# A change to a kernel

A Trainium2 kernel in raw Bass. Each change is traced through the code before it is run; then its result is given, and at the end why.

## The inputs

From the reference program:

~~~python
D_MODEL = 2048
BATCH = 1
SEQ = 256
DEPTH = 2
N_META = 16
HEAD_DIM = 64
SSM_WIDTH = D_MODEL // 2
SSM_GROUP = 16
SSM_GROUPS = SSM_WIDTH // SSM_GROUP
SSM_STATE = 64
FOX_WIDTH = D_MODEL // 4
FOX_HEADS = FOX_WIDTH // HEAD_DIM
DSA_WIDTH = D_MODEL - SSM_WIDTH - FOX_WIDTH
DSA_HEADS = DSA_WIDTH // HEAD_DIM
KV_RANK = D_MODEL // 16
IDX_HEADS = 16
IDX_DIM = 64
TOPK_MAX = 256
ROPE_THETA = 500000.0
ROT_DIM = HEAD_DIM // 4
D_FF = 11 * D_MODEL // 4
CONV_WIDTH = 3
Q_BLOCK = 128
LN_EPS = 1e-5
RMS_EPS = 1e-6
NEG_INF = -1e30
DT_MIN = 0.001
DT_MAX = 0.1
ALPHA = (2.0 * DEPTH) ** 0.25
BETA = (8.0 * DEPTH) ** -0.25
IN_SPLITS = (SSM_WIDTH, FOX_WIDTH, FOX_WIDTH, FOX_WIDTH, FOX_HEADS, DSA_WIDTH, KV_RANK,
             IDX_HEADS * IDX_DIM, IDX_DIM, IDX_HEADS)
IN_WIDTH = sum(IN_SPLITS)
SPLIT_POINTS = tuple(int(s) for s in np.cumsum(IN_SPLITS)[:-1])
GROUP_SPLIT_POINTS = (SSM_WIDTH, SSM_WIDTH + FOX_WIDTH)
kernel_name = 'hybrid_s5_fox_dsa_trunk'
~~~

The reference program's inputs, by name, type and shape:

~~~text
x: float32 [1, 256, 2048]
meta_tokens: float32 [16, 2048]
ln_in_g: float32 [2048]
ln_in_b: float32 [2048]
w_in: float32 [2, 2048, 4312]
ssm_lam_re: float32 [2, 64, 64]
ssm_lam_im: float32 [2, 64, 64]
ssm_log_dt: float32 [2, 64]
ssm_b_re: float32 [2, 64, 64, 16]
ssm_b_im: float32 [2, 64, 64, 16]
ssm_c_re: float32 [2, 64, 16, 64]
ssm_c_im: float32 [2, 64, 16, 64]
ssm_d: float32 [2, 1024]
ssm_glu_w: float32 [2, 1024, 1024]
ssm_glu_b: float32 [2, 1024]
fox_f_bias: float32 [2, 8]
kv_norm_g: float32 [2, 128]
w_kv_up: float32 [2, 128, 1024]
mix_norm_g: float32 [2, 2048]
w_out: float32 [2, 2048, 2048]
ln1_g: float32 [2, 2048]
ln1_b: float32 [2, 2048]
w_up: float32 [2, 2048, 11264]
conv_w: float32 [2, 3, 11264]
conv_b: float32 [2, 11264]
w_down: float32 [2, 5632, 2048]
ln2_g: float32 [2, 2048]
ln2_b: float32 [2, 2048]
~~~

## The kernel

This version passes the check below. Parts that the changes do not touch are left out, as marked.

~~~python
from contextlib import ExitStack
import concourse.bass as bass
import numpy as np
from concourse import mybir
F32 = mybir.dt.float32
F32R = mybir.dt.float32r
ALU = mybir.AluOpType
ACT = mybir.ActivationFunctionType
AX_X = mybir.AxisListType.X
P = 128
D_MODEL, SEQ, N_META, DEPTH = 2048, 256, 16, 2
NT = SEQ + N_META
HEAD = 64
# ... lines 14 to 18 left out
D_FF = 11 * D_MODEL // 4
ALPHA = (2.0 * DEPTH) ** 0.25
# ... lines 21 to 24 left out
SCALE = HEAD ** -0.5
TWO_PI_LOW = 6.283185
ROUND = 12582912.0
DT = D_MODEL // P
FT = D_FF // P
UT = SSM_W // P
ST = SSM_W // GROUP * STATE // P
MASK_T = 96
QT = [(s, min(MASK_T, NT - s)) for s in range(0, NT, MASK_T)]
NQ = len(QT)
KB = 4
SLOTS = 4
PHASES = {"in": (15, DT // KB, 1), "glu": (4, UT // KB, 4), "late": (2, DT // KB, 2), "gated": (8, UT // KB, 4),
# ... lines 38 to 42 left out
def first_block(layer, phase):
    names = list(PHASES)
    return layer * BLOCKS_PER_LAYER + sum(PHASES[n][0] * PHASES[n][1] for n in names[:names.index(phase)])
def first_group(layer, phase):
    names = list(PHASES)
    return layer * GROUPS_PER_LAYER + sum(PHASES[n][0] for n in names[:names.index(phase)])
def first_split(layer, phase):
    return layer * SPLIT_PER_LAYER + sum(PHASES[n][0] * PHASES[n][1] for n in SPLIT[:SPLIT.index(phase)])
def first_low(layer, phase):
    mine = ("in",) if phase == "in" else ("late", "gated", "fox", "out", "up", "down")
    size = {p: PHASES[p][0] * PHASES[p][1] for p in mine}
    return layer * sum(size.values()) + sum(size[p] for p in mine[:mine.index(phase)])
U0, CKV, FFIW, IQ0, FK0, FV0, FQ0, DQ0, IK, PADT = 0, 8, 9, 10, 18, 22, 26, 30, 34, 35
CH = 4
NJ = NT // CH
# ... lines 58 to 73 left out
CHUNKS = DT // 2
PIVOT = 3 * DT // 4
LAST_T0 = (N_META - 2, N_META)
UNITS = 2 * HEADS * NQ
S_BANKS = (4, 5, 3)
V_BANKS = (4, 5, 3, 0, 1, 7)
Y_BANKS = (2, 2, 2, 4, 5, 6)
# ... lines 81 to 92 left out
for _name, _cols in (("ln_in_g", DT), ("ln_in_b", DT), ("ln1_g", DEPTH * DT), ("ln1_b", DEPTH * DT),
                     ("ln2_g", DEPTH * DT), ("ln2_b", DEPTH * DT), ("mix_g", DEPTH * DT),
                     ("conv", DEPTH * FT * 8), ("glu_b", DEPTH * UT),
                     ("d_skip", DEPTH * UT), ("kv_g", DEPTH), ("f_bias", DEPTH),
                     ("lam_re", DEPTH * ST), ("lam_im", DEPTH * ST), ("log_dt", DEPTH * ST)):
# ... lines 98 to 102 left out
def hybrid_trunk(nc, x, stream, consts, params, ssm_b, ssm_c, w_kv, out):
    with ExitStack() as ctx:
# ... lines 105 to 108 left out
        def place(name, shape, dt=F32, at=None):
            size = 4 * int(np.prod(shape[1:]))
            where = cursor["at"] if at is None else at
            t = nc.alloc_sbuf_tensor_at(name, shape, dt, offset=where)
            if at is None:
                cursor["at"] += (size + 31) // 32 * 32
            return t, where + (size + 31) // 32 * 32
        h, _ = place("h", [P, DT, NT])
        x_lo, _ = place("x_lo", [P, DT, NT], F32R, at=base)
        raw, _ = place("raw", [P, SLOTS, KB, 2 * P])
        w_hi, _ = place("w_hi", [P, SLOTS, KB, 2 * P], F32R)
        par, _ = place("par", [P, PARAM_COLS])
        ones, _ = place("ones_p", [P, P])
        rstd, _ = place("rstd", [P, NT])
# ... lines 123 to 130 stand in the diff
        cpar, e = place("cpar", [P, 2, 8], at=e)
        w_lo, e = place("w_lo", [P, SLOTS, KB, 2 * P], F32R, at=e)
        w_lo_end = e
        hsum, _ = place("hsum", [P, 2, NT], at=ffn_end)
        assert e <= nc.sbuf_usable_end, (e, nc.sbuf_usable_end)
        end = nc.sbuf_usable_end
        sq_first, _ = place("sq_first", [P, DT, NT], at=high)
        sq_down, e = place("sq_down", [P, DT, NT], at=w_lo_end)
        assert e <= end, (e, end)
        proj, e = place("proj", [P, 36, NT], at=high)
        kv, e = place("kv", [P, 8, NT], at=e)
        y_lo = [place("gated_lo", [P, UT, NT], F32R, at=e)[0], place("attended_lo", [P, UT, NT], F32R, at=high)[0]]
        in_lo = [place("in_lo_a", [P, SLOTS // 2, KB, 2 * P], F32R, at=e)[0]]
        yssm, e = place("yssm", [P, UT, NT], at=e)
        gated_w = [place(f"gated_w{b}", [P, KB, 2 * P], F32R, at=a)[0] for b, a in enumerate(
            (high + 4 * NT * IQ0, high + 4 * NT * IQ0 + 4 * KB * 2 * P, high + 4 * NT * FV0, e))]
# ... lines 147 to 153 left out
        sq_out, _ = place("sq_out", [P, DT, NT], at=mixer_end)
# ... lines 155 to 166 left out
        y_at = (end - DT * NT * 4) // 32 * 32
        assert e <= y_at and w_lo_end <= y_at
        y_hi, e = place("y_hi", [P, DT, NT], F32R, at=y_at)
# ... lines 170 to 174 left out
        more_lo, e = place("in_lo_b", [P, SLOTS // 2, KB, 2 * P], F32R, at=e)
# ... lines 176 to 191 left out
        ps = ctx.enter_context(nc.psum_tensor("ps", [P, 8, 512], F32))
        def const(name, rows=P, cols=None):
            at, n = CONST[name]
            return cst[0:rows, at:at + (cols or n)]
        def rope_tile(r):
            if r < 9:
                return proj[:, IQ0 + r - 1 if r else IK, :]
            return kv[:, r - 9, :] if r < 13 else proj[:, DQ0 + r - 13, :]
# ... lines 200 to 205 left out
        def w_low(phase, slot):
            if phase == "in":
                return in_lo[slot // 2][:, slot % 2, :, :]
            return gated_w[slot][:, :, :] if phase in ("late", "gated", "fox", "out") else w_lo[:, slot, :, :]
        def rope_bank(r):
            return 2 if r >= 12 else 7
        def param(name, at, n=1, rows=P):
            o = PARAM[name][0] + at
            return par[0:rows, o:o + n]
        w_loaded = [sem(f"w_loaded{s}") for s in range(SLOTS)]
        block_used = sem("block_used")
        hi_made, in_lo_made, lo_made = sem("hi_made"), sem("in_lo_made"), sem("lo_made")
        psum_free = sem("psum_free")
# ... lines 219 to 224 left out
        h_made, xhi_made, xlo_made = sem("h_made"), sem("xhi_made"), sem("xlo_made")
        dt_made, freq_made, trig_made, c_made = (sem(n) for n in ("dt_made", "freq_made", "trig_made", "c_made"))
        turns_made, table_made, abs_made, zeroed = (sem(n) for n in ("turns_made", "table_made", "abs_made", "zeroed"))
# ... lines 228 to 243 left out
        yhi_made, ylo_made = sem("yhi_made"), sem("ylo_made")
# ... lines 245 to 250 left out
        def _(sp):
# ... lines 252 to 254 left out
            for b in range(SLOTS):
                sp.dma_start(raw[:, b, :, :], stream[b].rearrange("p (k m) -> p k m", k=KB)).then_inc(w_loaded[b], 16)
            for l in range(DEPTH):
                mixer, gates, ffn = (first_block(l, p) + SLOTS for p in ("in", "glu", "late"))
                end_at = min(first_block(l + 1, "in") + SLOTS, DEPTH * BLOCKS_PER_LAYER)
                for first, last, free, count in ((mixer, gates, in_lo_made, first_low(l, "in")),
                                                 (gates, ffn, block_used, gates - SLOTS),
                                                 (ffn, end_at, lo_made, first_low(l, "late"))):
                    with sp.Fori(0, (last - first) // SLOTS) as it:
                        for b in range(SLOTS):
                            src = stream[bass.ds(it * SLOTS + (first + b), 1), :, :].rearrange("a p (k m) -> p (a k) m", k=KB)
                            sp.wait_ge(free, it * SLOTS + (count + b + 1))
                            sp.dma_start(raw[:, b, :, :], src).then_inc(w_loaded[b], 16)
            for c in range(4):
                sp.wait_ge(h_made, CHUNKS * 2 * DEPTH + 2 * (c + 1))
# ... lines 270 to 272 left out
        def _(pool):
            nc.gpsimd.memset(ones[:, :], 1.0).then_inc(ones_made, 1)
            for l in range(DEPTH):
                if l:
                    pool.wait_ge(mean_made, 2 * l + 1)
                pool.dma_start(cst[:, :], consts).then_inc(mix_loaded, 16)
                pool.dma_start(wkv[:, :], w_kv[l]).then_inc(mix_loaded, 16)
                pool.dma_start(b_st[:, :, :, :, :], ssm_b[l]).then_inc(mix_loaded, 16)
                pool.dma_start(c_st[:, :, :, :, :], ssm_c[l]).then_inc(mix_loaded, 16)
# ... lines 282 to 290 stand in the diff
                with pe.Fori(0, groups // body) as it:
                    for g in range(body):
                        pe.wait_ge(psum_free, it * body + g0 + g + 1)
                        for b in range(blocks):
# ... lines 295 to 301 stand in the diff
                                mm = pe.matmul(ps[:, 4, 0:NT], ones[:, :], hsum[:, k, :], start=k == 0, stop=k == 1)
                            mm.then_inc(pivot_made, 1)
            def split_block(phase, slot, b, bank, tiles, rhs, ready=None, t0=0, part=range(KB)):
                lo_w = w_low(phase, slot)
                for kk in part:
                    k = b * KB + kk
                    if ready and k % 2 == 0:
                        pe.wait_ge(*ready(k))
                    hi, lo = (x[:, t0:NT] for x in rhs(k))
                    for j in range(2):
                        acc = ps[:, bank + j, t0:NT]
                        cols = slice(j * P, j * P + P)
                        pe.matmul(acc, lo_w[:, kk, cols], hi, start=k == 0, stop=False)
                        pe.matmul(acc, w_hi[:, slot, kk, cols], lo, start=False, stop=False)
# ... lines 316 to 321 stand in the diff
                for k in range(DT):
                    if k % 4 == 0:
                        pe.wait_ge(x_loaded[k // 4], 16)
                    mm = pe.matmul(ps[:, 4, 0:NT], ones[:, :], h[:, k, :], start=k == 0, stop=k == DT - 1)
                mm.then_inc(mean_made, 1)
                pe.wait_ge(sq_summed, 1)
                for k in range(2):
                    mm = pe.matmul(ps[:, 6, 0:NT], ones[:, :], sq_first[:, k, :], start=k == 0, stop=k == 1)
                mm.then_inc(var_made, 1)
            def layer_norm_sums(n):
                for g in range(PIVOT // 2, 8):
                    pe.wait_ge(centered, norm_base(n) + 4 + g - PIVOT // 2)
                    for k in range(2 * g, 2 * g + 2):
                        mm = pe.matmul(ps[:, 5, 0:NT], ones[:, :], h[:, k, :], start=k == PIVOT, stop=k == DT - 1)
                mm.then_inc(mean_made, 1)
                pe.wait_ge(sq_summed, n + 1)
                for k in range(4):
                    if k == 2:
                        pe.wait_ge(squared, norm_base(n) + 5)
                    tile = squares_of(n)[:, k if k < 2 else DT - 4 + k, :]
                    mm = pe.matmul(ps[:, 6, 0:NT], ones[:, :], tile, start=k == 0, stop=k == 3)
                mm.then_inc(var_made, 1)
            def decay_transposes(l, m):
# ... lines 345 to 347 left out
                for i in range(2 * CH):
                    mm = pe.transpose(ps[:, 4 + i // 4, i % 4 * P:i % 4 * P + P],
                                      abp[:, i // 2, i % 2, :, :].rearrange("p e q -> p (e q)"), const("ident"))
                mm.then_inc(abt_mm, 1)
            def chunk_kernel(l, m):
                pe.wait_ge(cap_made, l * UT + m + 1)
                pe.wait_ge(p_read, l * UT + m + 1)
                for c in range(2):
                    for e in range(4):
                        mm = pe.matmul(ps[32 * e:32 * e + 32, 6, 0:P], abp[:, CH - 1, c, e, :],
                                       cap[:, m % 2, c, e, 0:CH, :].rearrange("p k q -> p (k q)"), start=c == 0, stop=c == 1)
                mm.then_inc(k_mm, 1)
            def chunk_sums(l, m):
# ... lines 361 to 372 left out
                for c in range(2):
                    for s in range(CH):
                        for e in range(4):
                            rows = slice(32 * e, 32 * e + 32)
                            mm = pe.matmul(ps[:, 4 + e, c * NJ:c * NJ + NJ], abt[rows, s, c, :],
                                           proj[rows, U0 + m, s * NJ:s * NJ + NJ], start=s == 0, stop=s == CH - 1)
                mm.then_inc(p_made, 1)
            def chunk_outputs(l, m):
                pe.wait_ge(skip_made, l * UT + m + 1)
                pe.wait_ge(s_made, l * UT + m + 1)
                for k in range(CH):
                    pe.matmul(ps[:, 6, k * NJ:NT], kexp[:, k, :, :].rearrange("p e q -> p (e q)"),
                              proj[:, U0 + m, 0:(CH - k) * NJ], start=k == 0, stop=False)
                for r in range(CH):
                    for c in range(2):
                        for e in range(4):
                            mm = pe.matmul(ps[32 * e:32 * e + 32, 6, r * NJ + 1:r * NJ + NJ], cap[:, m % 2, c, e, r + 1, :],
                                           states[:, e, c, 0:NJ - 1], start=False, stop=r == CH - 1 and c == 1)
                mm.then_inc(y_mm, 1)
            def in_blocks(l, blocks):
                for n in blocks:
                    g, b = n // 4, n % 4
# ... lines 395 to 402 stand in the diff
                    r = ropes[half]
                    if r == 1:
                        pe.wait_ge(ckv_sd, l + 1)
                    elif r == 9:
                        pe.wait_ge(kv_made, 8 * (l + 1))
# ... lines 408 to 416 left out
                if half < len(kvs):
# ... lines 418 to 422 left out
                        pe.wait_ge(kv_made, l * 8 + t)
                    pe.matmul(ps[:, 7, 0:NT], wkv[:, t * P:(t + 1) * P], proj[:, PADT, :],
                              start=True, stop=True).then_inc(kv_mm, 1)
            def late_half(l, n):
                g, b = n // 8, n // 2 % 4
# ... lines 428 to 446 stand in the diff
                    pe.wait_ge(glu_sd, l + 1)
                pe.wait_ge(psum_free, first_group(l, "late") + (r - 13) // 2 + 1 + 2)
                pe.matmul(ps[:, rope_bank(r), 0:NT], const("perm"), rope_tile(r), start=True, stop=True).then_inc(rot_made, 1)
            def scores(l, n):
                kind, hd, q = n // (HEADS * NQ), n // NQ % HEADS, n % NQ
                qs, qn = QT[q]
                ke = qs + qn
                b = slice(64 * (hd % 2), 64 * (hd % 2) + 64)
# ... lines 455 to 457 left out
                if n == 2:
                    pe.wait_ge(psum_free, first_group(l, "late") + 2)
                if kind == 0:
                    pe.matmul(s, proj[b, FQ0 + hd // 2, qs:ke], proj[b, FK0 + hd // 2, 0:ke], start=True, stop=False)
                    pe.matmul(s, sel_r[:, HEADS + hd:HEADS + hd + 1].to_broadcast([P, qn]), cum[:, 0:ke],
                              start=False, stop=False)
                    mm = pe.matmul(s[:, qs:ke], ident_r[0:qn, 0:qn], causal_r[0:qn, 0:qn],
                                   start=False, stop=True)
                else:
                    pe.matmul(s, proj[b, DQ0 + hd // 2, qs:ke], kv[b, hd // 2, 0:ke], start=True, stop=False)
                    mm = pe.matmul(s, ident_r[0:qn, 0:qn], dsa_bias[0:qn, q, 0:ke], start=False, stop=True)
                mm.then_inc(score_made, 1)
            def prob_transposes(l, n):
# ... lines 471 to 475 left out
                for c in range(q + 1):
                    ks, kn = QT[c]
                    at = (q - c) * MASK_T
                    mm = pe.transpose(ps[0:kn, 6, at:at + qn], probs[0:qn, n % 3, ks:ks + kn], const("ident", qn, qn))
                mm.then_inc(ptr_made, 1)
            def weighted_values(l, n):
# ... lines 482 to 486 left out
                for c in range(q + 1):
                    ks, kn = QT[c]
                    mm = pe.matmul(ps[0:qn, 7, 0:HEAD], pt[0:kn, n % 2, q - c, 0:qn],
                                   v_tok[0:kn, kind, c, hd * HEAD:hd * HEAD + HEAD], start=c == 0, stop=c == q)
                mm.then_inc(o_made, 1)
            def transpose_values(l):
                for n in range(2 * NQ):
# ... lines 494 to 496 left out
                    for t in range(4):
                        src = proj[:, FV0 + t, ks:ks + kn] if n < NQ else kv[:, 4 + t, ks:ks + kn]
                        mm = pe.transpose(ps[0:kn, V_BANKS[n], t * P:t * P + P], src, const("ident"))
                    mm.then_inc(vt_made, 1)
            def index_scores(l, n):
                j, q = n // NQ, n % NQ
                qs, qn = QT[q]
                b = slice(64 * (j % 2), 64 * (j % 2) + 64)
                if n >= 4:
                    pe.wait_ge(idx_relu, l * 48 + n - 3)
                pe.matmul(ps[0:qn, 4 + n % 4, 0:qs + qn], proj[b, IQ0 + j // 2, qs:qs + qn],
                          proj[b, IK, 0:qs + qn], start=True, stop=True).then_inc(idx_mm, 1)
            def gate_half(l, i):
                g, n, part = i // 4, i // 2, i % 2
                if i % 4 == 0:
                    pe.wait_ge(psum_free, first_group(l, "glu") + g + 1)
                if part == 0:
                    pe.wait_ge(w_loaded[n % SLOTS], ((first_block(l, "glu") + n) // SLOTS + 1) * 16)
                for kk in range(2 * part, 2 * part + 2):
                    for j in range(2):
                        k = n % 2 * KB + kk
                        mm = pe.matmul(ps[:, 2 * (g % 2) + j, 0:NT], raw[:, n % SLOTS, kk, j * P:j * P + P],
                                       proj[:, U0 + k, :], start=k == 0, stop=k == UT - 1)
                if part:
                    mm.then_inc(block_used, 1)
            def output_transposes(l, kind, q):
# ... lines 523 to 527 left out
                for t in range(4):
                    mm = pe.transpose(ps[:, Y_BANKS[n], t * MASK_T:t * MASK_T + qn],
                                      y_tok[0:qn, kind, q, t * P:t * P + P], const("ident", qn, qn))
                mm.then_inc(yt_mm, 1)
            pe.wait_ge(ones_made, 1)
            first_norm_sums()
            for l in range(DEPTH):
# ... lines 535 to 540 stand in the diff
                    side_products(l, step, 0)
                    if step % 2 == 0:
                        in_blocks(l, blocks_at(step, 0) + blocks_at(step, 1))
                        if 1 <= m <= UT:
                            chunk_outputs(l, m - 1)
                        in_blocks(l, blocks_at(step, 2))
# ... lines 547 to 557 left out
                pe.wait_ge(psum_free, first_group(l, "in") + GROUPS_IN + 2)
                pe.wait_ge(y_read, UT * (l + 1))
                for q, (qs, qn) in enumerate(QT):
                    mm = pe.transpose(ps[0:qn, 6, 32 * q:32 * q + 24], proj[0:24, FFIW, qs:qs + qn], const("ident", 24, 24))
                mm.then_inc(iwt_made, 1)
# ... lines 563 to 575 left out
                for n in range(UNITS + 3):
# ... lines 577 to 583 left out
                    elif n < UNITS:
# ... lines 585 to 591 left out
                    if n == GATE_NORM:
                        pe.wait_ge(glu_summed, l + 1)
                        for j in range(2):
                            mm = pe.matmul(ps[:, 2, 0:NT], ones[:, :], gate_sq[:, 6 + j, :], start=j == 0, stop=j == 1)
                        mm.then_inc(glu_ms, 1)
                    if n in (FOX_NORM + 8, FOX_NORM + 10, FOX_NORM + 12):
                        output_transposes(l, 0, (n - FOX_NORM - 8) // 2)
                for n in range(4):
                    fox_block(l, n)
                for q in range(NQ):
# ... lines 602 to 613 stand in the diff
        def _(act):
            def cast(l, phase, n, loop=0):
                b = first_block(l, phase) + n
                slot = b % SLOTS
                act.wait_ge(w_loaded[slot], loop * (16 // SLOTS) + (b // SLOTS + 1) * 16)
                if b >= SLOTS:
                    act.wait_ge(block_used, loop + (b - SLOTS + 1))
                act.activation(w_hi[:, slot, :, :], raw[:, slot, :, :], ACT.Copy).then_inc(hi_made, 1)
            def layer_norm(n, gain, shift):
                if n == 0:
# ... lines 624 to 627 left out
                    act.activation(rstd[:, :], ps[:, 6, 0:NT], ACT.Sqrt, bias=LN_EPS, scale=1.0 / D_MODEL).then_inc(dev_made, 1)
# ... lines 629 to 632 left out
                for c in range(CHUNKS):
                    act.wait_ge(scaled, CHUNKS * n + c + 1)
                    for k in range(2 * c, 2 * c + 2):
                        last = act.activation(h[:, k, :], h[:, k, :], ACT.Identity, bias=param(shift[0], shift[1] + k),
                                              scale=param(gain[0], gain[1] + k))
                    last.then_inc(h_made, 1)
                    if n < 2 * DEPTH:
                        act.wait_ge(h_made, CHUNKS * n + c + 1)
                        act.activation(x_hi[:, 2 * c:2 * c + 2, :], h[:, 2 * c:2 * c + 2, :], ACT.Copy).then_inc(xhi_made, 1)
# ... lines 642 to 645 left out
            for n in range(SLOTS):
# ... lines 647 to 649 left out
            for l in range(DEPTH):
# ... lines 651 to 657 left out
                act.activation(flat[2], angle[:, :, :], ACT.Sin, scale=TWO_PI_LOW).then_inc(trig_made, 1)
                act.activation(flat[3], flat[1], ACT.Sin, bias=HALF_PI, scale=-TWO_PI_LOW).then_inc(trig_made, 1)
                def read_group(g):
                    act.wait_ge(block_used, first_block(l, "in") + 4 * (g + 1))
                    bank = 2 * (g % 2)
                    dst, src = proj[:, 2 * g:2 * g + 2, :], ps[:, bank:bank + 2, 0:NT]
                    if g < UT // 2:
                        dst = dst.rearrange("p m (r j) -> p m r j", r=CH)
                        src = src.rearrange("p m (j r) -> p m r j", r=CH)
# ... lines 667 to 672 stand in the diff
                    act.wait_ge(turns_made, n + 1)
                    if n:
                        act.wait_ge(s_made, n)
                    tr = turns[:, 0, :, :]
                    act.activation(turns[:, 1, :, :], tr, ACT.Abs).then_inc(abs_made, 1)
                    act.activation(table[:, 1, :, :], tr, ACT.Sin, scale=TWO_PI_LOW)
                    act.activation(table[:, 2, :, :], tr, ACT.Sin, scale=-TWO_PI_LOW)
                    act.activation(table[:, 3, :, :], tr, ACT.Sin, scale=TWO_PI_LOW)
                    act.wait_ge(abs_made, n + 1)
                    act.activation(table[:, 0, :, :], turns[:, 1, :, :], ACT.Sin, bias=HALF_PI, scale=-TWO_PI_LOW).then_inc(table_made, 1)
                def read_transposes(m):
                    act.wait_ge(abt_mm, l * UT + m + 1)
                    act.activation(abt[:, :, :, :].rearrange("p s c q -> p (s c q)").rearrange("p (b t) -> p b t", b=2), ps[:, 4:6, :],
                                   ACT.Copy).then_inc(abt_made, 1)
                def read_kernel(m):
                    act.wait_ge(k_mm, l * UT + m + 1)
                    for e in range(4):
                        rows = slice(32 * e, 32 * e + 32)
                        last = act.activation(kexp[rows, :, e, :], ps[rows, 6, 0:P].rearrange("p (k q) -> p k q", k=CH), ACT.Copy)
                    last.then_inc(kexp_made, 1)
                def read_outputs(m):
                    act.wait_ge(y_mm, l * UT + m + 1)
                    act.activation(proj[:, U0 + m, :].rearrange("p (j r) -> p r j", r=CH), ps[:, 6, 0:NT].rearrange("p (r j) -> p r j", r=CH),
                                   ACT.Copy).then_inc(y_read, 1)
# ... lines 697 to 700 left out
                for step in range(STEPS):
                    m = step // 2
                    if step == MS_STEP + 1:
                        act.wait_ge(ckv_ms, l + 1)
                        act.activation(rstd[:, :], ps[:, 7, 0:NT], ACT.Sqrt, bias=RMS_EPS, scale=1.0 / KV_RANK).then_inc(ckv_sd, 1)
# ... lines 706 to 711 left out
                    for i in range(4):
                        if i % 2 == 0 and kvs:
                            t = kvs[i // 2]
                            act.wait_ge(kv_mm, l * 8 + t + 1)
                            act.activation(kv[:, t, :], ps[:, 7, 0:NT], ACT.Copy).then_inc(kv_made, 1)
# ... lines 717 to 730 left out
                act.activation(proj[:, 0:UT, :], proj[:, 0:UT, :], ACT.Gelu_apprx_tanh).then_inc(gelu_made, 1)
                for n in range(6):
                    kn = QT[n % NQ][1]
                    act.wait_ge(vt_made, 6 * l + n + 1)
                    act.activation(v_tok[0:kn, n // NQ, n % NQ, :], ps[0:kn, V_BANKS[n], :], ACT.Copy).then_inc(v_made, 1)
                def gate_out(g):
                    if g < 4:
                        act.wait_ge(block_used, first_block(l, "glu") + 2 * (g + 1))
# ... lines 739 to 741 left out
                        sg.then_inc(psum_free, 1)
# ... lines 743 to 745 left out
                def half_cast(n):
                    if n % 2 == 0:
                        if n < GATED_FROM:
                            cast(l, "late", n // 2)
                        elif n < UNITS:
                            cast(l, "gated", (n - GATED_FROM) // 2)
                        else:
                            cast(l, "fox", (n - UNITS) // 2)
                for i in range(16):
                    for n in range(3 * i, 3 * i + 3):
# ... lines 756 to 759 left out
                        act.activation(relu[0:qn, n % 4, 0:qs + qn], ps[0:qn, 4 + n % 4, 0:qs + qn], ACT.Relu,
                                       scale=SCALE).then_inc(idx_relu, 1)
# ... lines 762 to 777 left out
                def output_deviations(kind):
                    act.wait_ge(ysq, 6 * l + NQ * (kind + 1))
                    for q in range(NQ):
                        n = NQ * kind + q
                        qn = QT[q][1]
                        act.activation(stat[0:qn, 4, n:n + 1], stat[0:qn, 3, n:n + 1], ACT.Sqrt, bias=RMS_EPS,
                                       scale=1.0 / 512).then_inc(ysd, 1)
                def high_part(c):
# ... lines 786 to 789 left out
                    src = yssm[:, 4 * c:4 * c + 4, :] if c < 2 else proj[:, 4 * c - 8:4 * c - 4, :]
                    act.activation(y_hi[:, 4 * c:4 * c + 4, :], src, ACT.Copy).then_inc(yhi_made, 1)
                for n in range(UNITS + 3):
                    if n < UNITS:
                        qs, qn = QT[n % NQ]
                        act.wait_ge(max_made, l * UNITS + n + 1)
                        if n >= 3:
                            act.wait_ge(ptr_made, l * UNITS + n - 2)
                        act.activation(probs[0:qn, n % 3, 0:qs + qn], ps[0:qn, S_BANKS[n % 3], 0:qs + qn], ACT.Exp,
                                       bias=stat[0:qn, 0, n % 4:n % 4 + 1],
                                       accum_out=stat[0:qn, 1, n % 4:n % 4 + 1]).then_inc(prob_made, 1)
# ... lines 801 to 807 stand in the diff
                        qn = QT[q][1]
                        act.wait_ge(ptr_made, l * UNITS + m + 1)
                        if m >= 2:
                            act.wait_ge(o_made, l * UNITS + m - 1)
                        act.activation(pt[0:MASK_T, m % 2, 0:q + 1, 0:qn],
                                       ps[0:MASK_T, 6, 0:NQ * MASK_T].rearrange("p (c t) -> p c t", c=NQ)[:, 0:q + 1, 0:qn],
                                       ACT.Copy).then_inc(pt_made, 1)
                    if n >= 3:
# ... lines 816 to 820 left out
                        act.activation(y_tok[0:qn, kind, q, hd * HEAD:(hd + 1) * HEAD], ps[0:qn, 7, 0:HEAD], ACT.Copy,
                                       scale=stat[0:qn, 2, m % 4:m % 4 + 1]).then_inc(o_read, 1)
                    if n == GATE_NORM + 2:
                        act.wait_ge(glu_ms, l + 1)
                        act.activation(rstd[:, :], ps[:, 2, 0:NT], ACT.Sqrt, bias=RMS_EPS, scale=1.0 / SSM_W).then_inc(glu_sd, 1)
# ... lines 826 to 847 left out
                layer_norm(ln, ("ln1_g", l * DT), ("ln1_b", l * DT))
                def convolve(g, odd, i=0):
                    n = FT * l + g
                    conv_at = PARAM["conv"][0] + n * 8
                    if isinstance(i, int):
                        src = par_t(conv_at + 8 * i)
                    else:
                        src = par[:, bass.ds(i * 8 + conv_at, 8)]
                    act.activation(cpar[:, odd, :], src, ACT.Copy).then_inc(cpar_made, 1)
                    act.wait_ge(cpar_made, i + n + 1)
                    act.wait_ge(block_used, i * 4 + (first_block(l, "up") + 4 * (g + 1)))
                    for j in range(2):
                        act.activation(conv[:, odd, j, :], ps[:, 2 * odd + j, 0:NT], ACT.Identity,
                                       bias=cpar[:, odd, j:j + 1], scale=cpar[:, odd, 2 + j:3 + j]).then_inc(conv_a, 1)
                    act.wait_ge(psum_free, i + (first_group(l, "up") + g + 3))
# ... lines 863 to 865 left out
                with act.Fori(0, FT - 2, 2) as i:
# ... lines 867 to 870 left out
                for n in range(4):
                    cast(l, "up", 4 * (FT - 1) + n)
                convolve(FT - 2, 0)
                for n in range(4):
                    cast(l, "down", n)
                convolve(FT - 1, 1)
                blocks = PHASES["down"][1]
# ... lines 878 to 886 left out
        def _(dve):
            steps = {"n": 0}
            def mark(ins):
                steps["n"] += 1
                ins.then_inc(dve_step, 1)
                return steps["n"]
            def after(n=None):
                dve.wait_ge(dve_step, steps["n"] if n is None else n)
            def spread(ap, n):
                return ap.unsqueeze(1).to_broadcast([ap.shape[0], n, ap.shape[1]])
            def low_part(l, phase, n, loop=0):
                b = first_block(l, phase) + n
                slot = b % SLOTS
                dve.wait_ge(hi_made, loop + (first_split(l, phase) + n + 1))
                dve.tensor_tensor(w_low(phase, slot), raw[:, slot, :, :], w_hi[:, slot, :, :].bitcast(F32),
                                  ALU.subtract).then_inc(in_lo_made if phase == "in" else lo_made, 1)
            def first_norm_stats():
                dve.wait_ge(mean_made, 1)
                for c in range(4):
                    h4 = h[:, 4 * c:4 * c + 4, :]
                    dve.scalar_tensor_tensor(out=h4, in0=spread(ps[:, 4, 0:NT], 4), scalar=-1.0 / D_MODEL, in1=h4,
                                             op0=ALU.mult, op1=ALU.add).then_inc(centered, 1)
                for c in range(1, 4):
# ... lines 910 to 912 left out
                    mark(dve.tensor_tensor(sq_first[:, 0:4, :], sq_first[:, 0:4, :], sq_first[:, 4 * c:4 * c + 4, :], ALU.add))
                after()
                dve.tensor_tensor(sq_first[:, 0:2, :], sq_first[:, 0:2, :], sq_first[:, 2:4, :], ALU.add).then_inc(sq_summed, 1)
            def take_pivot(n, c):
# ... lines 917 to 919 left out
                dve.scalar_tensor_tensor(out=h[:, t, :], in0=spread(ps[:, 4, 0:NT], t.stop - t.start), scalar=-1.0 / (P * PIVOT),
                                         in1=h[:, t, :], op0=ALU.mult, op1=ALU.add).then_inc(centered, 1)
            def fold_squares(n, c):
# ... lines 923 to 926 left out
                if c < 3:
                    mark(dve.tensor_tensor(sq[:, 0:4, :], sq[:, 0:4, :], sq[:, 4 * c:4 * c + 4, :], ALU.add))
                else:
                    mark(dve.tensor_tensor(sq[:, 0:2, :], sq[:, 0:2, :], sq[:, 2:4, :], ALU.add))
                    after()
                    dve.tensor_tensor(sq[:, 0:2, :], sq[:, 0:2, :], sq[:, PIVOT:PIVOT + 2, :], ALU.add).then_inc(sq_summed, 1)
            def layer_norm(n, low_parts=None):
                if n:
# ... lines 935 to 943 left out
                    def unshift(c):
                        h4 = h[:, 4 * c:4 * c + 4, :]
                        return mark(dve.tensor_tensor(h4, h4, spread(shift, 4), ALU.add))
# ... lines 947 to 958 left out
                for c in range(CHUNKS + 2):
                    if c < CHUNKS:
                        if n and c % 2 == 0:
                            after(unshifted[c // 2])
                        h2 = h[:, 2 * c:2 * c + 2, :]
                        dve.tensor_tensor(h2, h2, spread(rstd[:, :], 2), ALU.mult).then_inc(scaled, 1)
# ... lines 965 to 968 left out
                    if c >= 2 and n < 2 * DEPTH:
                        dve.wait_ge(xhi_made, CHUNKS * n + c - 1)
                        t = slice(2 * c - 4, 2 * c - 2)
                        dve.tensor_tensor(x_lo[:, t, :], h[:, t, :], x_hi[:, t, :].bitcast(F32),
                                          ALU.subtract).then_inc(xlo_made, 1)
            def residual(l, phase, g):
# ... lines 975 to 986 stand in the diff
                                                  op0=ALU.mult, op1=ALU.add))
                if g < PIVOT // 2 and phase not in ("gated", "fox"):
                    after()
                    n = PIVOT // 2 * (2 * l + (phase == "down")) + g
                    if g == 2:
                        dve.wait_ge(pivot_made, 2 * (2 * l + (phase == "down")) + 1)
                    if g == 0:
                        dve.tensor_copy(hsum[:, :, :], h2).then_inc(h_summed, 1)
                    else:
                        dve.wait_ge(h_summed, n)
                        dve.tensor_tensor(hsum[:, :, :], hsum[:, :, :], h2, ALU.add).then_inc(h_summed, 1)
            def turns_of(l, m):
# ... lines 999 to 1006 left out
                mark(dve.tensor_scalar(turns[:, 1, :, :], turns[:, 0, :, :], ROUND, ROUND, ALU.add, ALU.subtract))
# ... lines 1008 to 1022 left out
            def input_powers(l, m):
                n = l * UT + m
                dve.wait_ge(zeroed, 3 * (l + 1))
# ... lines 1026 to 1028 left out
                for half in range(2):
                    rows = slice(64 * half, 64 * half + 64)
# ... lines 1031 to 1042 left out
            def output_powers(l, m):
# ... lines 1044 to 1047 left out
                for half in range(2):
                    rows = slice(64 * half, 64 * half + 64)
                    last = dve.tensor_tensor(
                        cap[rows, m % 2, :, :, :, GROUP * half:GROUP * half + GROUP].rearrange("p c e k q -> p (c e) k q"),
                        terms[rows, 0, :, :, :], terms[rows, 1, :, :, :], ALU.add)
                last.then_inc(cap_made, 1)
            def kernel_skip(l, m):
                n = l * UT + m
                dve.wait_ge(kexp_made, n + 1)
                dve.scalar_tensor_tensor(out=kexp[:, 0, :, :], in0=const("ident").rearrange("p (e q) -> p e q", e=4),
                                         scalar=param("d_skip", n), in1=kexp[:, 0, :, :], op0=ALU.mult, op1=ALU.add).then_inc(skip_made, 1)
# ... lines 1059 to 1077 left out
            def make_states(l, m):
# ... lines 1079 to 1082 left out
                dve.tensor_tensor(states[:, :, :, :], t1, t2, ALU.add).then_inc(s_made, 1)
            dve.memset(rstd[:, :], 0.0).then_inc(psum_free, 2)
            dve.wait_ge(par_loaded, 16)
            layer_norm(0, (0, "in"))
            for l in range(DEPTH):
# ... lines 1088 to 1157 left out
                def rope(r):
# ... lines 1159 to 1162 left out
                    dve.tensor_tensor(rope_tile(r), rope_tile(r), side[:, 0, :], ALU.add).then_inc(roped, 1)
                def side_work(step, half):
# ... lines 1165 to 1169 left out
                    if step == MS_STEP and half == 0:
                        dve.wait_ge(psum_free, first_group(l, "in") + CKV // 2 + 1 + 2)
                        dve.tensor_tensor(side[:, 1, :], proj[:, CKV, :], proj[:, CKV, :], ALU.mult).then_inc(ckv_sq, 1)
# ... lines 1173 to 1236 left out
                def gate_apply(g):
                    dve.wait_ge(psum_free, first_group(l, "glu") + g + 3)
                    y2 = yssm[:, 2 * g:2 * g + 2, :]
                    dve.tensor_tensor(y2, y2, proj[:, U0 + 2 * g:U0 + 2 * g + 2, :], ALU.mult).then_inc(glu_made, 1)
# ... lines 1241 to 1248 left out
                for n in range(IDX_HEADS * NQ):
                    j, q = n // NQ, n % NQ
                    qs, qn = QT[q]
                    acc = work[0:qn, 0, q, 0:qs + qn]
                    src, wt = relu[0:qn, n % 4, 0:qs + qn], iw_tok[0:qn, q, 8 + j:9 + j]
                    dve.wait_ge(idx_relu, l * 48 + n + 1)
                    if j == 0:
                        dve.tensor_scalar(acc, src, wt, None, ALU.mult).then_inc(idx_used, 1)
                    else:
                        dve.wait_ge(idx_used, l * 48 + n - 2)
                        dve.scalar_tensor_tensor(out=acc, in0=src, scalar=wt, in1=acc, op0=ALU.mult,
                                                 op1=ALU.add).then_inc(idx_used, 1)
# ... lines 1261 to 1306 left out
                def low_y(c):
                    dve.wait_ge(yhi_made, 4 * l + c + 1)
                    src = yssm[:, 4 * c:4 * c + 4, :] if c < 2 else proj[:, 4 * c - 8:4 * c - 4, :]
                    dve.tensor_tensor(y_lo[c // 2][:, 4 * (c % 2):4 * (c % 2) + 4, :], src, y_hi[:, 4 * c:4 * c + 4, :].bitcast(F32),
                                      ALU.subtract).then_inc(ylo_made, 1)
                for n in range(UNITS + 2):
# ... lines 1313 to 1330 left out
                    if n == 1:
# ... lines 1332 to 1334 left out
                        dve.tensor_tensor(gate_sq[:, 6:8, :], gate_sq[:, 6:8, :], gate_sq[:, 4:6, :], ALU.add).then_inc(glu_summed, 1)
# ... lines 1336 to 1391 left out
                def convolve(g, odd, i=0):
# ... lines 1393 to 1405 left out
                    last.then_inc(psum_free, 1)
# ... lines 1407 to 1426 left out
                blocks = PHASES["down"][1]
# ... lines 1428 to 1446 left out
        at, n = CONST[name]
# ... lines 1448 to 1468 left out
    for part in (slice(0, HEADS), slice(32, 32 + HEADS)):
# ... lines 1470 to 1472 left out
def lay_out(i):
# ... lines 1474 to 1478 left out
        at = np.cumsum([0, 1024, 512, 512, 512, 8, 512, 128, 1024, 64, 16])
# ... lines 1480 to 1493 left out
    def tiles(a):
# ... lines 1495 to 1523 left out
~~~

## The check

Each version is built for the chip and then run in the instruction-level simulator with its race detector on. The run must end, and the outputs must be finite and agree with the reference within bounds. A version can fail by a data race, a semaphore race, a deadlock, NaN or inf, wrong values, a read of memory that it has not written, or a refusal by the build. The simulator fills memory that was never written with NaN and refuses most reads of bytes that still belong to an earlier tile.

## Change 1, to the kernel above

~~~diff
--- before.py
+++ after.py
@@ -123,8 +123,8 @@
         low = cursor["at"]
         x_hi, e = place("x_hi", [P, DT, NT], F32R, at=low)
         high = e
-        g_hi, e = place("g_hi", [P, FT, NT], F32R, at=high)
-        g_lo, ffn_end = place("g_lo", [P, FT, NT], F32R, at=e)
+        g_both, ffn_end = place("g_both", [P, 2, FT, NT], F32R, at=high)
+        g_hi, g_lo = g_both[:, 0, :, :], g_both[:, 1, :, :]
         conv, e = place("conv", [P, 2, 2, NT], at=ffn_end)
         gate, e = place("gate", [P, 2, NT], at=e)
         prod, e = place("prod", [P, 2, NT], at=e)
@@ -282,9 +282,14 @@
                 nc.gpsimd.memset(abp[:, :, :, :, :], 0.0).then_inc(zeroed, 1)
                 nc.gpsimd.memset(cap[:, :, :, :, :, :], 0.0).then_inc(zeroed, 1)
                 nc.gpsimd.memset(kexp[:, :, :, :], 0.0).then_inc(zeroed, 1)
+                if l == DEPTH - 1:
+                    nc.gpsimd.memset(proj[:, IQ0:IQ0 + 8, 0:LAST_T0[0]], 0.0).then_inc(zeroed, 1)
+                    nc.gpsimd.memset(proj[:, FQ0:FQ0 + 8, 0:LAST_T0[0]], 0.0).then_inc(zeroed, 1)
         @block.tensor
         def _(pe):
-            def products(l, phase, rhs, ready, t0=0):
+            def query_t0(l):
+                return LAST_T0[0] if l == DEPTH - 1 else 0
+            def products(l, phase, rhs, ready, t0=0, wide=None):
                 groups, blocks, body = PHASES[phase]
                 b0, g0 = first_block(l, phase), first_group(l, phase)
                 s0 = first_low(l, phase)
@@ -295,7 +300,10 @@
                             n = g * blocks + b
                             slot = (b0 + n) % SLOTS
                             pe.wait_ge(lo_made, it * (body * blocks) + (s0 + n + 1))
-                            split_block(phase, slot, b, 2 * (g % 2), blocks * KB, rhs, ready if g == 0 else None, t0)
+                            if wide:
+                                wide_block(phase, slot, b, 2 * (g % 2), blocks * KB, wide, ready if g == 0 else None, t0)
+                            else:
+                                split_block(phase, slot, b, 2 * (g % 2), blocks * KB, rhs, ready if g == 0 else None, t0)
                         if phase != "up" and g == 2:
                             pe.wait_ge(h_summed, it * body + (PIVOT // 2 * (2 * l + (phase == "down")) + 2))
                             for k in range(2):
@@ -316,6 +324,19 @@
                         mm = pe.matmul(acc, w_hi[:, slot, kk, cols], hi, start=False, stop=k == tiles - 1)
                 if KB - 1 in part:
                     mm.then_inc(block_used, 1)
+            def wide_block(phase, slot, b, bank, tiles, both, ready, t0):
+                lo_w, n = w_low(phase, slot), NT - t0
+                for kk in range(KB):
+                    k = b * KB + kk
+                    if ready and k % 2 == 0:
+                        pe.wait_ge(*ready(k))
+                    hi_lo = both(k)[:, :, t0:NT]
+                    for j in range(2):
+                        cols = slice(j * P, j * P + P)
+                        pe.matmul(ps[:, bank + j, 0:2 * n].rearrange("p (h t) -> p h t", h=2), w_hi[:, slot, kk, cols], hi_lo,
+                                  start=k == 0, stop=False)
+                        mm = pe.matmul(ps[:, bank + j, 0:n], lo_w[:, kk, cols], hi_lo[:, 0, :], start=False, stop=k == tiles - 1)
+                mm.then_inc(block_used, 1)
             def x_parts(k):
                 return x_hi[:, k, :], x_lo[:, k, :]
             def first_norm_sums():
@@ -395,8 +416,9 @@
                     if b == 0:
                         pe.wait_ge(psum_free, first_group(l, "in") + g + 1)
                     pe.wait_ge(in_lo_made, first_low(l, "in") + n + 1)
+                    query = IQ0 <= 2 * g < IQ0 + 8 or FQ0 <= 2 * g < FQ0 + 4
                     split_block("in", (first_block(l, "in") + n) % SLOTS, b, 2 * (g % 2), DT, x_parts,
-                                (lambda k: (xlo_made, CHUNKS * 2 * l + k // 2 + 1)) if g == 0 else None)
+                                (lambda k: (xlo_made, CHUNKS * 2 * l + k // 2 + 1)) if g == 0 else None, query_t0(l) if query else 0)
             def side_products(l, step, half):
                 ropes, kvs = ROPE_STEPS.get(step, ()), KV_STEPS.get(step, ())
                 if half < len(ropes):
@@ -428,19 +450,21 @@
                 if n % 8 == 0:
                     pe.wait_ge(psum_free, first_group(l, "late") + 2 * g + 1)
                 pe.wait_ge(lo_made, first_low(l, "late") + n // 2 + 1)
-                split_block("late", (first_block(l, "late") + n // 2) % SLOTS, b, 0, DT, x_parts, part=range(2 * (n % 2), 2 * (n % 2) + 2))
+                split_block("late", (first_block(l, "late") + n // 2) % SLOTS, b, 0, DT, x_parts, None, query_t0(l),
+                            range(2 * (n % 2), 2 * (n % 2) + 2))
             def gated_half(l, n):
                 g, b = n // 4, n // 2 % 2
                 if n % 4 == 0:
                     pe.wait_ge(psum_free, first_group(l, "gated") + g + 2)
                 pe.wait_ge(lo_made, first_low(l, "gated") + n // 2 + 1)
                 split_block("gated", (first_block(l, "gated") + n // 2) % SLOTS, b, 0, UT, lambda k: (y_hi[:, k, :], y_lo[0][:, k, :]),
-                            (lambda k: (ylo_made, 4 * l + k // 4 + 1)) if n < 4 else None, part=range(2 * (n % 2), 2 * (n % 2) + 2))
+                            (lambda k: (ylo_made, 4 * l + k // 4 + 1)) if n < 4 else None, query_t0(l),
+                            range(2 * (n % 2), 2 * (n % 2) + 2))
             def fox_block(l, n):
                 pe.wait_ge(psum_free, first_group(l, "fox") + n + (1 if n else 2))
                 pe.wait_ge(lo_made, first_low(l, "fox") + n + 1)
                 split_block("fox", (first_block(l, "fox") + n) % SLOTS, 0, 2 * (n % 2), KB, lambda k: (y_hi[:, UT + k, :], y_lo[1][:, k, :]),
-                            (lambda k: (ylo_made, 4 * l + 3)) if n == 0 else None)
+                            (lambda k: (ylo_made, 4 * l + 3)) if n == 0 else None, query_t0(l))
             def late_rope(l, r):
                 pe.wait_ge(roped, l * ROPES + r)
                 if r == 13:
@@ -535,6 +559,7 @@
                 ln = 2 * l + 1
                 in_blocks(l, range(4))
                 pe.wait_ge(mix_loaded, 64 * (l + 1))
+                pe.wait_ge(zeroed, 3 * (l + 1) + (2 if l == DEPTH - 1 else 0))
                 for step in range(STEPS):
                     m = step // 2
                     pe.wait_ge(psum_free, first_group(l, "in") + groups_before(step - 1) + 2)
@@ -602,12 +627,12 @@
                     output_transposes(l, 1, q)
                 for n in range(4, 8):
                     fox_block(l, n)
-                products(l, "out", lambda k: (y_hi[:, UT + KB + k, :], y_lo[1][:, KB + k, :]), lambda k: (ylo_made, 4 * l + 4))
+                products(l, "out", lambda k: (y_hi[:, UT + KB + k, :], y_lo[1][:, KB + k, :]), lambda k: (ylo_made, 4 * l + 4), query_t0(l))
                 pe.wait_ge(psum_free, first_group(l, "out") + 8 + 2)
                 layer_norm_sums(ln)
                 products(l, "up", x_parts, lambda k: (xlo_made, CHUNKS * ln + k // 2 + 1), LAST_T0[0] if l == DEPTH - 1 else 0)
                 products(l, "down", lambda k: (g_hi[:, k, :], g_lo[:, k, :]), lambda k: (g_made, FT * l + k + 2),
-                         LAST_T0[1] if l == DEPTH - 1 else 0)
+                         LAST_T0[1] if l == DEPTH - 1 else 0, (lambda k: g_both[:, :, k, :]) if l == DEPTH - 1 else None)
                 pe.wait_ge(psum_free, first_group(l, "down") + 8 + 2)
                 layer_norm_sums(ln + 1)
         @block.scalar
@@ -667,6 +692,8 @@
                     if 2 * g == CKV:
                         for half in range(2):
                             act.activation(proj[64 * half:64 * half + 64, IK, :], ps[64:P, bank + 1, 0:NT], ACT.Copy)
+                    if l == DEPTH - 1 and (IQ0 <= 2 * g < IQ0 + 8 or FQ0 <= 2 * g < FQ0 + 4):
+                        dst, src = dst[:, :, LAST_T0[0]:NT], src[:, :, LAST_T0[0]:NT]
                     act.activation(dst, src, ACT.Copy, scale=SCALE if FQ0 <= 2 * g < FQ0 + 4 else 1.0).then_inc(psum_free, 1)
                 def wave_table(m):
                     n = l * UT + m
@@ -801,7 +828,8 @@
                     if n in (7, 15):
                         g = n // 8
                         act.wait_ge(block_used, first_block(l, "late") + 4 * (g + 1))
-                        act.activation(proj[:, DQ0 + 2 * g:DQ0 + 2 * g + 2, :], ps[:, 0:2, 0:NT], ACT.Copy, scale=SCALE).then_inc(psum_free, 1)
+                        t = slice(LAST_T0[0] if l == DEPTH - 1 else 0, NT)
+                        act.activation(proj[:, DQ0 + 2 * g:DQ0 + 2 * g + 2, t], ps[:, 0:2, t], ACT.Copy, scale=SCALE).then_inc(psum_free, 1)
                     if 2 <= n < UNITS // 2 + 2:
                         m = n - 2
                         q = m % NQ
@@ -975,12 +1003,22 @@
                 blocks = PHASES[phase][1]
                 bank = 0 if phase == "gated" else 2 * (g % 2)
                 dve.wait_ge(block_used, first_block(l, phase) + blocks * (g + 1))
-                h2, acc = h[:, 2 * g:2 * g + 2, :], ps[:, bank:bank + 2, 0:NT]
+                h2, t = h[:, 2 * g:2 * g + 2, :], slice(LAST_T0[phase == "down"] if l == DEPTH - 1 else 0, NT)
+                acc = ps[:, bank:bank + 2, t]
                 if phase in ("fox", "out"):
-                    dve.tensor_tensor(h2, h2, acc, ALU.add).then_inc(psum_free, 1)
+                    dve.tensor_tensor(h2[:, :, t], h2[:, :, t], acc, ALU.add).then_inc(psum_free, 1)
                     dve.wait_ge(psum_free, first_group(l, phase) + g + 3)
+                elif phase == "down" and l == DEPTH - 1:
+                    n = NT - LAST_T0[1]
+                    mark(dve.scalar_tensor_tensor(out=h2[:, :, t], in0=x_lo[:, 2 * g:2 * g + 2, t].bitcast(F32), scalar=ALPHA,
+                                                  in1=ps[:, bank:bank + 2, 0:n], op0=ALU.mult, op1=ALU.add))
+                    after()
+                    dve.tensor_tensor(h2[:, :, t], h2[:, :, t], ps[:, bank:bank + 2, n:2 * n], ALU.add).then_inc(psum_free, 1)
+                    dve.wait_ge(psum_free, first_group(l, phase) + g + 3)
+                    mark(dve.scalar_tensor_tensor(out=h2, in0=x_hi[:, 2 * g:2 * g + 2, :].bitcast(F32), scalar=ALPHA, in1=h2,
+                                                  op0=ALU.mult, op1=ALU.add))
                 else:
-                    dve.scalar_tensor_tensor(out=h2, in0=x_lo[:, 2 * g:2 * g + 2, :].bitcast(F32), scalar=ALPHA,
+                    dve.scalar_tensor_tensor(out=h2[:, :, t], in0=x_lo[:, 2 * g:2 * g + 2, t].bitcast(F32), scalar=ALPHA,
                                              in1=acc, op0=ALU.mult, op1=ALU.add).then_inc(psum_free, 1)
                     dve.wait_ge(psum_free, first_group(l, phase) + g + 3)
                     mark(dve.scalar_tensor_tensor(out=h2, in0=x_hi[:, 2 * g:2 * g + 2, :].bitcast(F32), scalar=ALPHA, in1=h2,
~~~

### Trace

1. The hunks in order.
- `g_hi`, `g_lo` become halves of one tensor `g_both` [P, 2, 44, 272], at `high`.
- Pool, last layer: two memsets of `proj[:, 10:18, 0:14]` and `proj[:, 26:34, 0:14]`, each `then_inc(zeroed, 1)`.
- PE: `query_t0` (14 in layer 1, else 0); `products` gains `wide`.
- `wide_block`: one matmul over 2·n columns of bank `bank + j`, one over n; increments `block_used`.
- `in_blocks`: query groups start at column 14 in layer 1.
- `late_half`, `gated_half`, `fox_block`, `products("out")`: same `t0`.
- PE gains `wait_ge(zeroed, 3 * (l + 1) + 2)` in layer 1.
- `products("down")` goes wide in layer 1.
- ACT `read_group` and the late copy: columns 14:272 only.
- DVE `residual`: column slice `t`, and a new two-half read for down in layer 1.

2. Layout. `g_both` is 2·44·272·4 = 95744 bytes. Each old half was 47872 bytes = 1496·32, so no padding lay between them and `ffn_end` is unchanged. The step between halves is 44·272 = 11968 elements, under the 32768 that the Trainium skill, "SBUF — State Buffer", gives as the failing value for the 16-bit step. It stays inside one partition row. Space and addressing hold.

3. The `zeroed` count. Increments come from Pool only:
- layer 0: `abp` 1, `cap` 2, `kexp` 3;
- layer 1: `abp` 4, `cap` 5, `kexp` 6, then new: IQ memset 7, FQ memset 8.

Waiters:
- PE, new: l=0 waits for 3, l=1 for `3*2 + 2` = 8. At l=0 the layer-1 increments are behind `pool.wait_ge(mean_made, 2 * l + 1)` = 3, which PE raises only later, so 3 means all three. At l=1, 8 is the total of all increments. Both are met by one set only, and both are reachable.
- DVE, unchanged: `input_powers` has `dve.wait_ge(zeroed, 3 * (l + 1))`. At l=0 it is 3. At l=1 it is 6.

4. Is the DVE wait for 6 still met by one set of increments? Before the change 6 was the last value. Now five memsets are issued back to back, with no wait between them, and 6 is reached when any three of the five have completed. The answer depends on whether Pool memsets complete in issue order. The Trainium skill, "GPSIMD Engine Reference", says an instruction completes when all eight Q7 cores are done, each core serves its own 16 partitions, and a core starts the next instruction once it has finished its share. It warns that consecutive Pool instructions are no barrier between cores. All five memsets span 128 partitions and read nothing, so every core takes its share of `kexp` before its share of the `proj` memsets. The seventh increment needs every core through the fourth memset, hence past the third. For writes, completion is the drain into SBUF, and the Trainium skill does not say outright that increments fire in order, but the per-core FIFO supports it. On that order 6 means `abp`, `cap`, `kexp`. This is the weakest wait of the change; it closes on queue order, not on a code line.

5. Who last used the memset bytes? `proj` sits at `high` and overlays `g_both`. Tile 10 of `proj` is bytes 10880 onward, inside `g_hi`; tiles 26..33 likewise (33·1088 < 47872). Layer 0's down matmuls read them. Pool waits for `mean_made >= 3`. Increments: `first_norm_sums` 1, `layer_norm_sums(1)` 2, `layer_norm_sums(2)` 3. The third follows `pe.wait_ge(psum_free, first_group(l, "down") + 8 + 2)`, so all down blocks are read out. `sq_down` is at `w_lo_end`, above `ffn_end`, and `hsum` is at `ffn_end`; neither overlaps. `sq_first` at `high` is dead after norm 0. The overwrite is ordered.

6. Memset against ACT's writes. Query groups: 2g in 10..17 gives g = 5..8; 2g in 26..29 gives g = 13, 14. ACT writes columns 14:272 of those tiles, Pool columns 0:14: disjoint. The late copy writes tiles 30..33, columns 14:272, and the second memset covers 26..33. Group 4 (2g = 8 = CKV) also writes tile IK = 34, outside the range. None of these groups has g < 4, so the 4-D rearranged `dst` is never sliced.

7. Readers of the zeroed columns. The rope matmuls, in the step loop and in `late_rope`, read `rope_tile(r)` whole; both lie after `pe.wait_ge(zeroed, 8)`. DVE `rope(r)` reads and writes the same tiles; its waits are in left-out lines, and it adds a term derived from the `rot_made` matmul. `input_powers` gives DVE only 6, so its order after increments 7 and 8 comes through PE. For q = 0 `scores` reads `proj[b, FQ0.., 0:96]` and `proj[b, DQ0.., 0:96]`, and `index_scores` reads `proj[b, IQ0.., 0:96]`, on PE, after the wait. Zero queries give finite scores for tokens 0..13.

`gated_w` 0 and 1 start at tile IQ0 and span 8192 bytes, inside tiles 10..17 (8704). They are written in the late phase, after `hi_made` for late blocks, long after PE passed 8.

8. Can the new PE wait deadlock? It comes after `in_blocks(l, range(4))`. Pool depends only on `mean_made`, already raised. No cycle forms.

9. `wide_block`, layer 1, t0 = 16, n = 256. Output `ps[:, bank + j, 0:512]` is exactly one bank of 512 fp32; the moving operand is [128, 2, 256] = 512 columns, the maximum. At k=0 `start=True` writes all 512 columns and sets their bits; the `lo_w` matmul adds onto 0:256. At k=1..43 both add. Columns 0:256 hold w_hi·hi + w_lo·hi, 256:512 hold w_hi·lo: the three old terms. `stop` falls on the narrow matmul only; the Trainium skill, "PSUM — Partial Sum Buffer", says the last-matmul flag has no effect. `block_used` rides on the last matmul, once per block, and matmuls complete in program order. `ready(k)` is unchanged. The loop slot and bank arithmetic is the same as in `split_block`. The old down already read `g` from column 16.

10. `residual`, down, layer 1. h[16:] = α·x_lo + ps[0:256]; `after()`; h[16:] += ps[256:512] with `psum_free`; wait `g + 3`; then h = α·x_hi + h. The first two instructions have one PSUM input each, shapes [P, 2, 256]. `psum_free` rises once per group and after both PSUM reads, the first being complete through `after()`. `after()` uses static counts; the existing `after()` in this function is static too, and whether the call sits in a hardware loop is in left-out lines. The extra `mark` raises the count consistently.

11. Columns 0:14 of `h` in layer 1. Gated: untouched by the first op, then h += α·x_hi: finite. Fox, out: untouched. After ln1 these columns are wrong but finite; norms are per column. Up starts at 14, the width-3 convolution for token 16 needs 14 and 15, both computed. Keys and values (FK, FV, IK, CKV, U) stay full width. Down leaves 0:16 finite, and the output is the 256 sequence tokens. At l=0, `t` is 0:272 and behaviour is unchanged. In the phases that the change narrows no stale PSUM column is read, since ACT and DVE slice there as PE does.

12. Weighing. No fault is certain. The possible ones: the DVE wait `zeroed >= 6` with two further increments in flight (semaphore race, closed only by Pool's order); DVE `rope` on the zeroed columns, ordered through unseen waits; a build objection to the 512-column two-level output. The riskiest new access is the Pool memset into `proj` and its first read, closed by `pool.wait_ge(mean_made, 2 * l + 1)` before it and `pe.wait_ge(zeroed, 3 * (l + 1) + 2)` after it. The version is expected to pass, with moderate confidence.

Verdict before the run: it passes the check (chance of passing: 62 in 100).

### Result

The version read memory that it had not written, or went out of bounds.

~~~text
RuntimeError: Attempt to read data for sbuf tensor h_49 (id: 6) accessed memory that's potentially conflicting with
  - x_lo_50 (line 112, 
~~~

## Trying a fix

The message says that a read of `h_49` (id 6) met bytes that belong to `x_lo_50`; its line 112 is the allocation in `place`, and the text is cut after that. `h` and `x_lo` very likely share `base` (a left-out line): `x_lo` is made from `h`, and `residual` turns it back into `h`. Before, the first operation wrote all 272 columns as `h`. Change 1 narrowed it to `t`, from 14 in "gated" and from 16 in "down" of layer 1. Columns 0:14 or 0:16 stay `x_lo`, yet the `x_hi` operation reads `h2` whole. The first "gated" group of layer 1 would meet it. Slicing that operation too would only move the refusal to `hsum` and the norm, so a full-width write must come first, in both phases.

~~~diff
--- before.py
+++ after.py
@@ -1009,13 +1009,18 @@
                     dve.tensor_tensor(h2[:, :, t], h2[:, :, t], acc, ALU.add).then_inc(psum_free, 1)
                     dve.wait_ge(psum_free, first_group(l, phase) + g + 3)
-                elif phase == "down" and l == DEPTH - 1:
-                    n = NT - LAST_T0[1]
-                    mark(dve.scalar_tensor_tensor(out=h2[:, :, t], in0=x_lo[:, 2 * g:2 * g + 2, t].bitcast(F32), scalar=ALPHA,
-                                                  in1=ps[:, bank:bank + 2, 0:n], op0=ALU.mult, op1=ALU.add))
+                elif l == DEPTH - 1:
+                    mark(dve.tensor_tensor(h2, x_lo[:, 2 * g:2 * g + 2, :].bitcast(F32), x_hi[:, 2 * g:2 * g + 2, :].bitcast(F32),
+                                           ALU.add))
                     after()
-                    dve.tensor_tensor(h2[:, :, t], h2[:, :, t], ps[:, bank:bank + 2, n:2 * n], ALU.add).then_inc(psum_free, 1)
+                    if phase == "down":
+                        n = NT - LAST_T0[1]
+                        mark(dve.scalar_tensor_tensor(out=h2[:, :, t], in0=h2[:, :, t], scalar=ALPHA,
+                                                      in1=ps[:, bank:bank + 2, 0:n], op0=ALU.mult, op1=ALU.add))
+                        after()
+                        dve.tensor_tensor(h2[:, :, t], h2[:, :, t], ps[:, bank:bank + 2, n:2 * n], ALU.add).then_inc(psum_free, 1)
+                    else:
+                        dve.scalar_tensor_tensor(out=h2[:, :, t], in0=h2[:, :, t], scalar=ALPHA, in1=acc,
+                                                 op0=ALU.mult, op1=ALU.add).then_inc(psum_free, 1)
                     dve.wait_ge(psum_free, first_group(l, phase) + g + 3)
-                    mark(dve.scalar_tensor_tensor(out=h2, in0=x_hi[:, 2 * g:2 * g + 2, :].bitcast(F32), scalar=ALPHA, in1=h2,
-                                                  op0=ALU.mult, op1=ALU.add))
                 else:
                     dve.scalar_tensor_tensor(out=h2[:, :, t], in0=x_lo[:, 2 * g:2 * g + 2, t].bitcast(F32), scalar=ALPHA,
~~~

In layer 1 the sum of both parts now writes every column of `h2` before any read of it as `h`. The used columns are then scaled and get the products. One `psum_free` per group remains, and the number of marks per call is unchanged. Columns before `t` stay unscaled but finite. Rounding moves slightly. The main risk is a fault that the first one hid, such as the two-level 512-column output. Chance of passing: 72 in 100.

The patched version passed the check.

The run confirms that writing `h2` whole before reading it as `h` removes the refusal, in a version not run on a chip. The try's "a full-width write must come first" is too strong: by the rule, writing the skipped columns would do. The message itself reports that bytes of `h` and `x_lo` overlap; that both start at the same address rests on a left-out line. The added wait puts the sum before `psum_free` in "gated". No run tested the "down" part alone.

## Why change 1 failed

The deciding rule is the checker's, given under "The check": most reads of bytes that still belong to an earlier tile are refused, this read of `h2` among them. What protected these lines before the change was the full-width `out=h2` of the first operation in "gated" and "down", which reclaimed every byte.

By the code only the checker objects: the bytes hold finite values, norms work per column, and "up" starts at column 14. The patch therefore only quiets the check: it gives the skipped columns other values, which no output uses, and the used columns the same values up to rounding.

The trace in hindsight. Step 11 went wrong: "Gated: untouched by the first op, then h += α·x_hi: finite." It asked whether columns 0:14 were finite and assumed they still held `h`. Step 10 passed "then h = α·x_hi + h" the same way for columns 0:16.

No step looked at where `x_lo` is placed. `at=base` does not advance the cursor, `h` is placed just before it, and `residual`, in "gated" and "down", rebuilds `h` from `x_lo` and `x_hi` without reading the old `h`. Together these point to the overlay, although the value of `base` is not printed. Asking who last wrote `h2[:, :, 0:14]`, and under which name, leads to the `x_lo` subtraction.

The counts in steps 2, 3, 5, 6, 7 and 9 hold. Step 12 left the read of `h2` out of its list and named the Pool memset as the riskiest access. The wait `zeroed >= 6` of step 4 and the 512-column output of `wide_block` stand unchanged in the patched version, which passed; that pass settles nothing about Pool's completion order on a chip.

To carry over. When a change narrows a write to a column slice, check every later read of that tensor that reaches outside the slice, and where it shares an address with another tensor through `at=`, name who last wrote the skipped columns and under which name.
